# A change to a kernel

A Trainium2 kernel in Tile. Each change is traced through the code before it is run; then its result is given, and at the end why.

## The inputs

From the reference program:

~~~python
D_MODEL = 2048
BATCH = 1
SEQ = 256
DEPTH = 2
CHUNK = 64
Q_BLOCK = 128
D_MIX = D_MODEL
D_ATT = D_MIX // 2
D_SSM = D_MIX - D_ATT
N_HEADS = 8
HEAD_DV = D_ATT // N_HEADS
HEAD_DK = HEAD_DV // 2
SSM_GROUP = 16
N_GROUPS = D_SSM // SSM_GROUP
STATE = 64
N_BUCKETS = 32
MAX_DISTANCE = 128
EPS = 1e-6
NEG_INF = -1e30
D_IN = 4 * D_ATT + 2 * D_SSM
kernel_name = "hybrid_diffattn_s5_parallel_heads"
_drawn_inputs = setup_inputs
def setup_inputs(seed: int = 0) -> dict:
    key = jax.random.key(seed)
    ks = jax.random.split(key, 20)
    f32 = jnp.float32
    nrm = lambda k, shape, s: jax.random.normal(k, shape, f32) * s
    x = jax.random.normal(ks[0], (BATCH, SEQ, D_MODEL), f32)
    rel_bias = nrm(ks[1], (N_BUCKETS, N_HEADS), 0.1)
    pre_norm_g = 1.0 + nrm(ks[2], (DEPTH, D_MODEL), 0.02)
    post_norm_g = 1.0 + nrm(ks[3], (DEPTH, D_MODEL), 0.02)
    w_in = nrm(ks[4], (DEPTH, D_MODEL, D_IN), D_MODEL ** -0.5)
    lambda_q1 = nrm(ks[5], (DEPTH, HEAD_DK), 0.1)
    lambda_k1 = nrm(ks[6], (DEPTH, HEAD_DK), 0.1)
    lambda_q2 = nrm(ks[7], (DEPTH, HEAD_DK), 0.1)
    lambda_k2 = nrm(ks[8], (DEPTH, HEAD_DK), 0.1)
    subln_g = 1.0 + nrm(ks[9], (DEPTH, HEAD_DV), 0.02)
    ssm_a_re = -0.5 + nrm(ks[10], (DEPTH, N_GROUPS, STATE), 0.01)
    ssm_a_im = (math.pi * jnp.arange(STATE, dtype=f32))[None, None, :] + nrm(ks[11], (DEPTH, N_GROUPS, STATE), 0.01)
    ssm_log_dt = jax.random.uniform(ks[12], (DEPTH, N_GROUPS), f32, math.log(1e-3), math.log(1e-1))
    ssm_b_re = nrm(ks[13], (DEPTH, N_GROUPS, STATE, SSM_GROUP), (2 * SSM_GROUP) ** -0.5)
    ssm_b_im = nrm(ks[14], (DEPTH, N_GROUPS, STATE, SSM_GROUP), (2 * SSM_GROUP) ** -0.5)
    ssm_c_re = nrm(ks[15], (DEPTH, N_GROUPS, SSM_GROUP, STATE), (2 * STATE) ** -0.5)
    ssm_c_im = nrm(ks[16], (DEPTH, N_GROUPS, SSM_GROUP, STATE), (2 * STATE) ** -0.5)
    ssm_d = nrm(ks[17], (DEPTH, D_SSM), 1.0)
    w_glu = nrm(ks[18], (DEPTH, D_SSM, 2 * D_SSM), D_SSM ** -0.5)
    w_out = nrm(ks[19], (DEPTH, D_MIX, D_MODEL), D_MIX ** -0.5)
    return {"x": x, "rel_bias": rel_bias, "pre_norm_g": pre_norm_g, "post_norm_g": post_norm_g,
            "w_in": w_in, "lambda_q1": lambda_q1, "lambda_k1": lambda_k1,
            "lambda_q2": lambda_q2, "lambda_k2": lambda_k2, "subln_g": subln_g,
            "ssm_a_re": ssm_a_re, "ssm_a_im": ssm_a_im, "ssm_log_dt": ssm_log_dt,
            "ssm_b_re": ssm_b_re, "ssm_b_im": ssm_b_im, "ssm_c_re": ssm_c_re,
            "ssm_c_im": ssm_c_im, "ssm_d": ssm_d, "w_glu": w_glu, "w_out": w_out}
def setup_inputs(seed=0):
    import zlib
    import numpy as np
    out = dict(_drawn_inputs(seed))
    spreads = {}
    factors = {'subln_g': 2.802,
     'ssm_a_re': 8.0,
     'ssm_b_re': 3.039,
     'ssm_b_im': 3.097,
     'ssm_c_re': 3.063,
     'ssm_c_im': 3.01}
    for name, (base, spread) in spreads.items():
        noise = np.random.default_rng([zlib.crc32(name.encode()), seed]).standard_normal(out[name].shape)
        drawn = base * np.exp(spread * noise) if base else spread * noise
        out[name] = __import__('jax').numpy.asarray(drawn.astype(out[name].dtype))
    for name, factor in factors.items():
        out[name] = (out[name] * factor).astype(out[name].dtype)
    return out
~~~

## The kernel

This version passes the check below.

~~~python
import math
from collections import deque
from contextlib import ExitStack
import concourse.bass as bass
import concourse.tile as tile
from concourse import mybir
from concourse._compat import with_exitstack
from concourse.masks import make_identity
F32 = mybir.dt.float32
F32R = mybir.dt.float32r
I32 = mybir.dt.int32
AF = mybir.ActivationFunctionType
ALU = mybir.AluOpType
AX = mybir.AxisListType
DEPTH = 2
D = 2048
HEADS = 8
NPAIR = 32
EPS = 1e-6
NEG = -1e30
MAGIC = 12582912.0
SC = 70
Y0 = 76
GELU_C = math.sqrt(2.0 / math.pi)
BUCKET_STARTS = [0, 1, 2, 3, 4, 5, 6, 7, 8, 12, 16, 23, 32, 46, 64, 91]
COL = {"q": 0, "k": 1024, "v": 2048, "za": 3072, "u": 4096, "zs": 5120}
@with_exitstack
def hybrid_trunk(ctx: ExitStack, tc, x, rel_bias, pre_norm_g, post_norm_g, w_in, lambda_q1, lambda_k1,
                 lambda_q2, lambda_k2, subln_g, ssm_a_re, ssm_a_im, ssm_log_dt, ssm_b_re, ssm_b_im,
                 ssm_c_re, ssm_c_im, ssm_d, w_glu, w_out, onehot, out):
    nc = tc.nc
    V, A, P, G, SY = nc.vector, nc.scalar, nc.tensor, nc.gpsimd, nc.sync
    cp = ctx.enter_context(tc.tile_pool(name="cp", bufs=1))
    rp = ctx.enter_context(tc.tile_pool(name="rp", bufs=1))
    wp = ctx.enter_context(tc.tile_pool(name="wp", bufs=5))
    sp = ctx.enter_context(tc.tile_pool(name="sp", bufs=3))
    tp = ctx.enter_context(tc.tile_pool(name="tp", bufs=3))
    t5 = ctx.enter_context(tc.tile_pool(name="t5", bufs=2))
    ty = ctx.enter_context(tc.tile_pool(name="ty", bufs=1))
    scp = ctx.enter_context(tc.tile_pool(name="sc", bufs=1))
    st = ctx.enter_context(tc.tile_pool(name="st", bufs=2))
    pa = ctx.enter_context(tc.tile_pool(name="pa", bufs=4, space=bass.MemoryType.PSUM))
    pb = ctx.enter_context(tc.tile_pool(name="pb", bufs=4, space=bass.MemoryType.PSUM))
    dp = ctx.enter_context(tc.tile_pool(name="dp", bufs=1, space=bass.MemoryType.DRAM))
    def R(i, name, dt=F32):
        return rp.tile([128, 2048], dt, tag=f"r{i}", name=name)
    def side(name):
        return pb.tile([128, 512], F32, tag="side", name=name)
    def acc(name):
        return pa.tile([128, 512], F32, tag="acc", name=name)
    def tmp(name):
        return tp.tile([128, 256], F32, tag="tmp", name=name)
    def tmp5(name):
        return t5.tile([128, 512], F32, tag="tmp5", name=name)
    load = [0.0]
    pload = [0.0]
    def tpose(o, i, idn):
        P.transpose(o, i, idn)
        pload[0] += 0.85 * i.shape[0]
    def cost(o):
        n = 1
        for d in o.shape[1:]:
            n *= d
        load[0] += 68 + n / 0.96
        return 68 + n / 0.96
    def mm4(o, l, r, start, stop):
        n, m = r.shape[-1], l.shape[-1]
        pload[0] += max(4 * n, 512) / 2.4 / (128 // max(m, 32)) * (1.0 if m > 64 else 1.7)
        mm(o, l, r, start, stop)
    def mm(o, l, r, start, stop):
        P.matmul(o, lhsT=l, rhs=r, start=start, stop=stop, skip_group_check=True)
    def tt(o, a, b, op):
        V.tensor_tensor(o, a, b, op=op)
        return cost(o)
    def mul(o, a, b):
        return tt(o, a, b, ALU.mult)
    def stt(o, a, s, b, op0, op1):
        V.scalar_tensor_tensor(out=o, in0=a, scalar=s, in1=b, op0=op0, op1=op1)
        return cost(o)
    def ts(o, a, s1, s2, op0, op1=None):
        if op1 is None:
            V.tensor_scalar(o, a, s1, None, op0=op0)
        else:
            V.tensor_scalar(o, a, s1, s2, op0=op0, op1=op1)
        return cost(o)
    def act(o, i, f, **kw):
        A.activation(out=o, in_=i, func=f, **kw)
    ident = cp.tile([128, 128], F32, name="ident")
    ones = cp.tile([128, 128], F32, name="ones")
    eye16 = cp.tile([128, 16], F32, name="eye16")
    bias = cp.tile([128, HEADS, 256], F32, name="bias")
    prm = cp.tile([128, 50], F32, name="prm")
    apow = cp.tile([128, 2, 64, 4], F32, name="apow")
    a4s = cp.tile([128, 2, 64], F32, name="a4s")
    cf = cp.tile([128, 2, 64], F32, name="cf")
    nlam = cp.tile([128, 2], F32, name="nlam")
    rbc = cp.tile([128, 256], F32, name="rbc")
    rst = cp.tile([128, 2, 2], F32, name="rst")
    ssx = cp.tile([128, 2, 4], F32, name="ssx")
    sso = cp.tile([128, 2, 4], F32, name="sso")
    t0t = cp.tile([128, 8, 112], F32, name="t0t")
    t0 = cp.tile([128, 2, 4, 4, 32], F32, name="t0")
    tabs = dp.tile([128, 3072], F32, name="tabs")
    tab = dp.tile([8, 384], F32, name="tab")
    uds = dp.tile([128, 2048], F32, name="uds")
    xsave = dp.tile([256, D], F32, name="xsave")
    pre_g = [prm[:, 16 * l:16 * l + 16] for l in range(2)]
    dsk = [prm[:, 32 + 8 * l:40 + 8 * l] for l in range(2)]
    subg = [prm[:, 48 + l:49 + l] for l in range(2)]
    w_in_v = [w_in[l].rearrange("(k p) c -> p k c", p=128) for l in range(2)]
    w_glu_v = [w_glu[l].rearrange("(k p) c -> p k c", p=128) for l in range(2)]
    w_out_v = [w_out[l].rearrange("(k p) c -> p k c", p=128) for l in range(2)]
    chunks = []
    for l in range(DEPTH):
        chunks += [(l, "U4", n) for n in range(4)] + [(l, "u", b) for b in range(4, 8)]
        for seg in ("q", "k"):
            chunks += [(l, seg, b) for b in range(8)]
        for n in range(2):
            for seg in ("v", "za"):
                chunks += [(l, seg, 4 * n + j) for j in range(4)]
        for seg, n in (("zs", 8), ("glu", 8), ("out", 16)):
            chunks += [(l, seg, b) for b in range(n)]
    NCH = len(chunks)
    LAYER = NCH // DEPTH
    raw = {}
    split = {}
    def emit_dma(hs):
        if hs >= 2 * NCH:
            return
        l, seg, b = chunks[hs // 2]
        h = hs % 2
        t = wp.tile([128, 1024], F32, tag="raw", name="raw")
        raw[hs] = t
        if seg in ("u", "q", "k", "zs"):
            c0 = COL[seg] + 128 * b
            src = w_in_v[l][:, 8 * h:8 * h + 8, c0:c0 + 128]
        elif seg == "glu":
            c0 = 1024 * (1 - h) + 128 * b
            src = w_glu_v[l][:, :, c0:c0 + 128]
        elif seg == "U4":
            src = w_in_v[l][:, 4 * b + 2 * h:4 * b + 2 * h + 2, COL["u"]:COL["u"] + 512]
        elif seg == "out":
            k0, c0 = 4 * (b % 4) + 2 * h, 512 * (b // 4)
            src = w_out_v[l][:, k0:k0 + 2, c0:c0 + 512]
        else:
            k0, c0 = 4 * (b % 4) + 2 * h, COL[seg] + 512 * (b // 4)
            src = w_in_v[l][:, k0:k0 + 2, c0:c0 + 512]
        SY.dma_start(out=t.rearrange("p (k c) -> p k c", k=src.shape[1]), in_=src)
    weave = deque()
    def fill(budget):
        while budget > 0 and weave:
            try:
                budget -= next(weave[0])
            except StopIteration:
                weave.popleft()
    def emit_hi(hs):
        if hs >= 2 * NCH:
            return
        hi = sp.tile([128, 1024], F32R, tag="hi", name="hi")
        act(hi, raw[hs], AF.Copy)
        split[hs] = (hi, None)
    def emit_lo(hs, budget):
        if hs >= 2 * NCH:
            return
        src, hi = raw.pop(hs), split[hs][0]
        lo = sp.tile([128, 1024], F32R, tag="lo", name="lo")
        hf = hi.bitcast(F32)
        if weave and budget > 0:
            fill(budget / 3)
            for p in range(2):
                c = slice(512 * p, 512 * p + 512)
                tt(lo[:, c], src[:, c], hf[:, c], ALU.subtract)
                fill(budget / 3)
        else:
            tt(lo, src, hf, ALU.subtract)
        split[hs] = (hi, lo)
    def newton(o, v, n):
        y = st.tile([128, n], F32, tag=f"nwy{n}", name="nwy")
        h = st.tile([128, n], F32, tag=f"nwh{n}", name="nwh")
        ts(y.bitcast(I32), v.bitcast(I32), 1, None, ALU.logical_shift_right)
        ts(y.bitcast(I32), y.bitcast(I32), -1.0, float(0x5F3759DF), ALU.mult, ALU.add)
        for it in range(3):
            mul(h, y, y)
            mul(h, h, v)
            if it < 2:
                stt(y, h, -3.0, y, ALU.add, ALU.mult)
                ts(v, v, 0.25, None, ALU.mult)
            else:
                stt(o, h, -3.0, y, ALU.add, ALU.mult)
    S = {}
    gens = []
    starts = {}
    def at(hs, g):
        starts.setdefault(hs, []).append(g)
    def advance(todo):
        again = []
        for g in todo:
            try:
                if next(g) == "psum":
                    again.append(g)
            except StopIteration:
                gens.remove(g)
        return again
    def run_first(hs):
        gens.extend(starts.pop(hs, []))
        return advance(list(gens))
    def run_second(todo):
        while todo:
            todo = advance(todo)
    def until(key):
        while key not in S:
            yield
    def load_params():
        pt = R(7, "pt")
        A.dma_start(out=pt[0:32, 0:128], in_=pre_norm_g.rearrange("l (k p) -> (l k) p", p=128))
        A.dma_start(out=pt[32:48, 0:128], in_=ssm_d.rearrange("l (k p) -> (l k) p", p=128))
        A.dma_start(out=pt[48:50, 0:128], in_=subln_g)
        G.dma_start(out=pt[0:64, 128:256], in_=ssm_a_re.rearrange("l (m g) p -> (l m) (g p)", g=2))
        G.dma_start(out=pt[64:128, 128:256], in_=ssm_a_im.rearrange("l (m g) p -> (l m) (g p)", g=2))
        G.dma_start(out=pt[0:64, 256:258], in_=ssm_log_dt.rearrange("l (m g) -> (l m) g", g=2))
        bt = R(8, "bt0")
        G.dma_start(out=bt[0:32, 0:384], in_=onehot)
        G.dma_start(out=bt[0:32, 384:392], in_=rel_bias)
        for i, v in enumerate((lambda_q1, lambda_k1, lambda_q2, lambda_k2)):
            G.dma_start(out=bt[:, 512 + 128 * i:640 + 128 * i].rearrange("p (l d) -> p l d", l=2),
                        in_=v.unsqueeze(0).to_broadcast([128, 2, 64]))
        S["pt"], S["bt0"] = pt, bt
    def params_gen():
        pt, bt = S["pt"], S["bt0"]
        V.tensor_copy(pt[0:64, 384:512].rearrange("p (g q) -> p g q", g=2),
                      pt[0:64, 256:258].unsqueeze(2).to_broadcast([64, 2, 64]))
        V.tensor_reduce(out=eye16, in_=ident.rearrange("p (a c) -> p c a", a=8), axis=AX.X, op=ALU.add)
        yield
        yield "psum"
        ps = side("psp")
        tpose(ps[:, 0:128], pt[:, 128:256], ident)
        tpose(ps[:, 128:192], pt[0:64, 384:512], ident[0:64, 0:64])
        mm4(ps[0:8, 192:512], bt[0:32, 384:392], bt[0:32, 0:320], True, True)
        ps2 = side("psp2")
        mm4(ps2[0:8, 0:64], bt[0:32, 384:392], bt[0:32, 320:384], True, True)
        w = pt[:, 512:].rearrange("p (a c) -> p a c", c=64)
        names = {}
        def T(nm):
            names.setdefault(nm, len(names))
            return w[:, names[nm]]
        act(T("ar"), ps[:, 0:64], AF.Copy)
        act(T("ai"), ps[:, 64:128], AF.Copy)
        act(T("ld"), ps[:, 128:192], AF.Copy)
        act(bt[0:8, 1024:1344], ps[0:8, 192:512], AF.Copy)
        act(bt[0:8, 1344:1408], ps2[0:8, 0:64], AF.Copy)
        weave.append(params_ops(T, bt))
        SY.dma_start(out=tab, in_=bt[0:8, 1024:1408])
        yield
        SY.dma_start(out=tabs, in_=tab.rearrange("h r -> (h r)").unsqueeze(0).to_broadcast([128, 3072]))
        yield
        SY.dma_start(out=bias, in_=bass.AP(tensor=tabs.tensor, offset=tabs.offset + 127,
                                          ap=[[3071, 128], [384, 8], [1, 256]]))
        G.memset(bias[0:64, :, 192:256], NEG)
    def both(*gs):
        gs = list(gs)
        while gs:
            for g in list(gs):
                try:
                    yield next(g)
                except StopIteration:
                    gs.remove(g)
    def params_ops(T, bt):
        def exp_ops(o, xin):
            c, t, n, r, q = T("ec"), T("et"), T("en"), T("er"), T("eq")
            yield ts(c, xin, -87.0, 88.0, ALU.max, ALU.min)
            yield ts(t, c, 1.4426950408889634, MAGIC + 127.0, ALU.mult, ALU.add)
            yield ts(n, t, MAGIC + 127.0, None, ALU.subtract)
            yield stt(r, n, -0.693359375, c, ALU.mult, ALU.add)
            yield stt(r, n, 2.12194440e-4, r, ALU.mult, ALU.add)
            yield ts(q, r, 1.0 / 5040, 1.0 / 720, ALU.mult, ALU.add)
            yield mul(q, q, r)
            for k in (120.0, 24.0, 6.0, 2.0, 1.0):
                yield stt(q, q, 1.0 / k, r, ALU.add, ALU.mult)
            yield ts(t.bitcast(I32), t.bitcast(I32), 23, None, ALU.logical_shift_left)
            yield stt(o, q, 1.0, t, ALU.add, ALU.mult)
        yield from exp_ops(T("dt"), T("ld"))
        yield mul(T("xr"), T("dt"), T("ar"))
        yield mul(T("th"), T("dt"), T("ai"))
        def trig_ops():
            t, n, r, x2, s, c = T("tt"), T("tn"), T("tr"), T("x2"), T("sn"), T("cs")
            yield ts(t, T("th"), 1.0 / (2 * math.pi), MAGIC, ALU.mult, ALU.add)
            yield ts(n, t, MAGIC, None, ALU.subtract)
            yield stt(r, n, -6.28125, T("th"), ALU.mult, ALU.add)
            yield stt(r, n, -1.93500518798828125e-3, r, ALU.mult, ALU.add)
            yield stt(r, n, -3.01991598e-7, r, ALU.mult, ALU.add)
            yield ts(r, r, 0.5, None, ALU.mult)
            yield mul(x2, r, r)
            sc = [1.0 / 6227020800, -1.0 / 39916800, 1.0 / 362880, -1.0 / 5040, 1.0 / 120, -1.0 / 6]
            cc = [1.0 / 479001600, -1.0 / 3628800, 1.0 / 40320, -1.0 / 720, 1.0 / 24, -0.5]
            yield ts(s, x2, sc[0], sc[1], ALU.mult, ALU.add)
            yield ts(c, x2, cc[0], cc[1], ALU.mult, ALU.add)
            yield mul(s, s, x2)
            yield mul(c, c, x2)
            for k in range(2, 6):
                yield stt(s, s, sc[k], x2, ALU.add, ALU.mult)
                yield stt(c, c, cc[k], x2, ALU.add, ALU.mult)
            yield stt(s, s, 1.0, r, ALU.add, ALU.mult)
            yield ts(c, c, 1.0, None, ALU.add)
            yield stt(c, c, 2.0, s, ALU.mult, ALU.mult)
            yield mul(x2, s, s)
            yield ts(x2, x2, -2.0, 1.0, ALU.mult, ALU.add)
        yield from both(exp_ops(T("mag"), T("xr")), trig_ops())
        x2, c = T("x2"), T("cs")
        pr = [apow[:, 0, :, e] for e in range(4)]
        pi = [apow[:, 1, :, e] for e in range(4)]
        yield mul(pr[0], T("mag"), x2)
        yield mul(pi[0], T("mag"), c)
        def cf_ops():
            yield ts(T("nr"), pr[0], 1.0, None, ALU.subtract)
            yield mul(T("den"), T("ar"), T("ar"))
            yield mul(T("d2"), T("ai"), T("ai"))
            yield tt(T("den"), T("den"), T("d2"), ALU.add)
            V.reciprocal(out=T("den"), in_=T("den"))
            yield cost(T("den"))
            for o, p, q, op in ((0, T("nr"), pi[0], ALU.add), (1, pi[0], T("nr"), ALU.subtract)):
                yield mul(T("d2"), p, T("ar"))
                yield mul(T("d3"), q, T("ai"))
                yield tt(T("d2"), T("d2"), T("d3"), op)
                yield mul(cf[:, o], T("d2"), T("den"))
        def pow_ops():
            for e, s, o in ((1, 0, 0), (2, 1, 0), (3, 1, 1)):
                yield mul(T("p2"), pr[s], pr[o])
                yield mul(T("p3"), pi[s], pi[o])
                yield tt(pr[e], T("p2"), T("p3"), ALU.subtract)
                yield mul(T("p2"), pr[s], pi[o])
                yield mul(T("p3"), pi[s], pr[o])
                yield tt(pi[e], T("p2"), T("p3"), ALU.add)
        yield from both(cf_ops(), pow_ops())
        V.tensor_copy(a4s[:, 1], pi[3])
        yield ts(a4s[:, 0], pi[3], -1.0, None, ALU.mult)
        S["pw"] = True
        lm = bt[:, 1536:1792].rearrange("p (a b) -> p a b", a=2)
        for j in range(2):
            yield mul(lm[:, j], bt[:, 512 + 256 * j:640 + 256 * j], bt[:, 640 + 256 * j:768 + 256 * j])
        le = bt[:, 1792:1796]
        V.tensor_reduce(out=le, in_=bt[:, 1536:1792].rearrange("p (a d) -> p a d", d=64), axis=AX.X, op=ALU.add)
        yield 300
        act(le, le, AF.Exp)
        for l in range(2):
            lam_init = 0.8 - 0.6 * math.exp(-0.3 * l)
            yield stt(nlam[:, l:l + 1], le[:, 2 + l:3 + l], -lam_init, le[:, l:l + 1], ALU.add, ALU.subtract)
        S["params"] = True
    def prep_gen(l, slots, w_first):
        K = f"{l}"
        cslot, wslots, gslots = slots
        bt = R(2, "bt")
        cn = R(cslot, "cn")
        cm = R(4, "cm")
        G.memset(cm, 0.0)
        bv = bt[:, 0:1024].rearrange("p (a m c) -> p a m c", a=2, m=NPAIR)
        for a, src in enumerate((ssm_b_re, ssm_b_im)):
            SY.dma_start(out=bv[:, a], in_=src[l].rearrange("(m g) p c -> (g p) m c", g=2))
        cd = cn.rearrange("p (a b d q) -> p a b d q", a=2, b=8, d=2)
        for a, src in enumerate((ssm_c_re, ssm_c_im)):
            for d in range(2):
                SY.dma_start(out=cd[:, a, :, d], in_=src[l].rearrange("(b g) c p -> (g c) b p", g=8))
        for _ in range(4):
            yield
        cv = cn.rearrange("p (a b q) -> p a b q", a=2, b=8)
        cmv = cm.rearrange("p (m a q) -> p m a q", m=NPAIR, a=2)
        ccv = bt[:, 1024:2048].rearrange("p (a m c) -> p a m c", a=2, m=NPAIR)
        for a in range(2):
            for hb in range(2):
                yield "psum"
                ps = side("psc")
                for j in range(4):
                    tpose(ps[:, 128 * j:128 * j + 128], cv[:, a, 4 * hb + j], ident)
                yield
                psv = ps.rearrange("p (m g c) -> p m g c", g=2, c=16)
                for d in range(2):
                    rows = slice(64 * d, 64 * d + 64)
                    act(cmv[rows, 16 * hb:16 * hb + 16, a, 16 * d:16 * d + 16], psv[rows, :, d], AF.Copy,
                        scale=1.0 if a == 0 else -1.0)
                    act(ccv[rows, a, 16 * hb:16 * hb + 16], psv[rows, :, d], AF.Copy)
        yield from until("pw")
        while l and not S["zfree"]:
            yield
        if l == 0:
            zb = rp.tile([128, 4096], F32, tag="big", name="zb")
            zt = [zb[:, 0:2048], zb[:, 2048:4096]]
        else:
            zt = [R(5, "z0"), R(6, "z1")]
        tcn = R(cslot, "ztmp")
        weave.append(z_ops(l, bv, zt, tcn))
        if not w_first:
            weave.append(g_ops(l, ccv, tcn, gslots))
        yield from until("z" + K)
        yield "psum"
        ps = side("pst")
        zv = [z.rearrange("p (a m q) -> p a m q", a=2, m=16) for z in zt]
        for b in range(8):
            for a in range(2):
                for q in range(4):
                    m = 4 * b + q
                    mm4(ps[32 * q:32 * q + 32, 64 * b:64 * b + 64], cmv[:, m, a], zv[m // 16][:, a, m % 16],
                       a == 0, a == 1)
        yield
        act(t0t[:, :, 0:64], ps.rearrange("p (b q) -> p b q", b=8), AF.Copy)
        yield
        dd = tcn[:, 896:1024].rearrange("p (b c) -> p b c", b=8)
        mul(dd, eye16.unsqueeze(1).to_broadcast([128, 8, 16]), dsk[l].unsqueeze(2).to_broadcast([128, 8, 16]))
        tt(t0t[:, :, 48:64], t0t[:, :, 48:64], dd, ALU.add)
        S["cmfree" + K] = True
        if not w_first:
            yield from until("g" + K)
        wi = []
        while l and not S["wfree"]:
            yield
        for b in range(8):
            if b % 4 == 0:
                wi.append(R(wslots[b // 4], "wi"))
            yield "psum"
            ps = side("psw")
            for pp in range(2):
                m = 4 * b + 2 * pp
                for a in range(2):
                    tpose(ps[:, 128 * (2 * pp + a):128 * (2 * pp + a) + 128],
                          zt[m // 16][:, 1024 * a + 64 * (m % 16):1024 * a + 64 * (m % 16) + 128], ident)
            yield
            psv = ps.rearrange("p (h a g q) -> p h a g q", h=2, a=2, g=2)
            wv = wi[b // 4].rearrange("p (b h r a q) -> p b h r a q", b=4, h=2, r=2, a=2)[:, b % 4]
            for r in range(2):
                for g in range(2):
                    act(wv[64 * g:64 * g + 64, :, r], psv[64 * r:64 * r + 64, :, :, g], AF.Copy)
        S["wi" + K] = [w.rearrange("p (b i q) -> p b i q", b=4, i=8) for w in wi]
        if w_first:
            weave.append(g_ops(l, ccv, tcn, gslots))
        yield
    def z_ops(l, bv, zt, tcn):
        cfl = [cf[:, a, 32 * l:32 * l + 32] for a in range(2)]
        apl = [apow[:, a, 32 * l:32 * l + 32, :] for a in range(2)]
        for hf in range(2):
            zv = zt[hf].rearrange("p (a m e c) -> p a m e c", a=2, m=16, e=4)
            zl = zv[:, :, :, 3]
            ms = slice(16 * hf, 16 * hf + 16)
            br, bi = bv[:, 0, ms], bv[:, 1, ms]
            cr = cfl[0][:, ms].unsqueeze(2).to_broadcast([128, 16, 16])
            ci = cfl[1][:, ms].unsqueeze(2).to_broadcast([128, 16, 16])
            t = tcn[:, 0:256].rearrange("p (m c) -> p m c", c=16)
            yield mul(zl[:, 0], br, cr)
            yield mul(t, bi, ci)
            yield tt(zl[:, 0], zl[:, 0], t, ALU.subtract)
            yield mul(zl[:, 1], bi, cr)
            yield mul(t, br, ci)
            yield tt(zl[:, 1], zl[:, 1], t, ALU.add)
            z0 = [zl[:, a].unsqueeze(2).to_broadcast([128, 16, 3, 16]) for a in range(2)]
            ap = [apl[a][:, ms, 0:3][:, :, ::-1].unsqueeze(3).to_broadcast([128, 16, 3, 16]) for a in range(2)]
            t = tcn[:, 0:768].rearrange("p (m e c) -> p m e c", e=3, c=16)
            yield mul(zv[:, 0, :, 0:3], z0[0], ap[0])
            yield mul(t, z0[1], ap[1])
            yield tt(zv[:, 0, :, 0:3], zv[:, 0, :, 0:3], t, ALU.subtract)
            yield mul(zv[:, 1, :, 0:3], z0[1], ap[0])
            yield mul(t, z0[0], ap[1])
            yield tt(zv[:, 1, :, 0:3], zv[:, 1, :, 0:3], t, ALU.add)
        S[f"z{l}"] = True
    def g_ops(l, ccv, tcn, gslots):
        while f"cmfree{l}" not in S:
            yield 100
        apl = [apow[:, a, 32 * l:32 * l + 32, :] for a in range(2)]
        gs = []
        for hf in range(2):
            gc = R(gslots[hf], "gc")
            gv = gc.rearrange("p (m a e c) -> p m a e c", m=16, a=2, e=4)
            ms = slice(16 * hf, 16 * hf + 16)
            cc = [ccv[:, a, ms].unsqueeze(2).to_broadcast([128, 16, 4, 16]) for a in range(2)]
            ap = [apl[a][:, ms].unsqueeze(3).to_broadcast([128, 16, 4, 16]) for a in range(2)]
            tg = tcn[:, 1024:2048].rearrange("p (m e c) -> p m e c", e=4, c=16)
            yield mul(gv[:, :, 0], cc[0], ap[0])
            yield mul(tg, cc[1], ap[1])
            yield tt(gv[:, :, 0], gv[:, :, 0], tg, ALU.subtract)
            yield mul(gv[:, :, 1], cc[0], ap[1])
            yield mul(tg, cc[1], ap[0])
            yield stt(gv[:, :, 1], gv[:, :, 1], -1.0, tg, ALU.mult, ALU.subtract)
            gs.append(gc)
        S[f"gc{l}"] = gs
        S[f"g{l}"] = True
    def build(l, n):
        xt = S["xt"]
        for j in range(2):
            ps = side("psx")
            for i in range(2):
                k = 4 * n + 2 * j + i
                for t in range(2):
                    tpose(ps[:, 256 * i + 128 * t:256 * i + 128 * t + 128],
                                xt[t][:, 128 * k:128 * k + 128], ident)
            for i in range(2):
                k = 4 * n + 2 * j + i
                pv = ps[:, 256 * i:256 * i + 256]
                act(S["hthi"][:, k], pv, AF.Copy, scale=pre_g[l][:, k:k + 1])
                stt(S["htlo"][:, k], pv, pre_g[l][:, k:k + 1], S["hthi"].bitcast(F32)[:, k], ALU.mult, ALU.subtract)
    def rstd_gen(l):
        xt = S["xt"]
        for n in range(4):
            for t in range(2):
                j = tmp5("junk")
                act(j, xt[t][:, 512 * n:512 * n + 512], AF.Square, accum_out=ssx[:, t, n:n + 1])
            yield
        v = st.tile([128, 2], F32, tag="nv", name="nv")
        V.tensor_reduce(out=v, in_=ssx, axis=AX.X, op=ALU.add)
        ts(v, v, 1.0 / D, EPS, ALU.mult, ALU.add)
        newton(rst[:, 0], v, 2)
        ts(rst[:, 1], rst[:, 0], -0.0625, None, ALU.mult)
        ts(rst[:, 0], rst[:, 0], -0.125, None, ALU.mult)
        dg = tmp("dg")
        for t in range(2):
            ts(dg[:, 128 * t:128 * t + 128], ident, rst[:, 0, t:t + 1], None, ALU.mult)
        yield
        yield "psum"
        ps = side("psr")
        mm4(ps[:, 0:256], ones, dg, True, True)
        act(rbc, ps[:, 0:256], AF.Copy)
        yield
    def u_store(b0):
        cut = lambda t: t.rearrange("p (m b c) -> p m (b c)", m=4, b=8)[:, :, 64 * b0:64 * b0 + 256]
        SY.dma_start(out=cut(uds), in_=cut(S["u"]))
    def u_load(b0):
        src = uds.rearrange("(q g n) (m r) -> g m n q r", q=4, g=2, m=4)
        dst = S["U"].rearrange("p (q b) c -> p q (b c)", q=4)
        c = slice(64 * b0, 64 * b0 + 256)
        for g in range(2):
            for m in range(4):
                r = 64 * g + 16 * m
                SY.dma_start(out=dst[r:r + 16, :, c], in_=src[g, m, :, :, c])
    def s_gen(l):
        yield from until(f"wi{l}")
        H = rp.tile([128, 2, NPAIR, 64], F32, tag="big", name="H")
        S["H"] = H
        G.memset(H[:, :, :, 0:1], 0.0)
        U = S["U"]
        for b in range(8):
            while b >= 4 and not S["u2"]:
                yield
            yield "psum"
            ps = side("pss")
            wi = S[f"wi{l}"][b // 4]
            for q in range(4):
                for a in range(2):
                    for g in range(2):
                        rows = slice(64 * g, 64 * g + 64)
                        c = 256 * a + 64 * q
                        mm4(ps[rows, c:c + 64], wi[rows, b % 4, 2 * q + a], U[rows, 8 * q + b], True, True)
            yield
            psv = ps.rearrange("p (a q c) -> p a q c", a=2, q=4)
            act(H[:, :, 4 * b:4 * b + 4, 1:64], psv[:, :, :, 0:63], AF.Copy)
        yield
        weave.append(scan_ops(l))
    def scan_ops(l):
        H = S["H"]
        ar = apow[:, 0, 32 * l:32 * l + 32, 3].unsqueeze(1).to_broadcast([128, 2, 32])
        ai = a4s[:, :, 32 * l:32 * l + 32]
        for s in range(2, 64):
            t1 = scp.tile([128, 2, 32], F32, tag="sc1", name="sc1")
            t2 = scp.tile([128, 2, 32], F32, tag="sc2", name="sc2")
            yield mul(t1, H[:, :, :, s - 1], ar) + SC
            yield mul(t2, H[:, ::-1, :, s - 1], ai)
            yield tt(t1, t1, H[:, :, :, s], ALU.add) + SC
            yield tt(H[:, :, :, s], t1, t2, ALU.add) + SC
        S[f"h{l}"] = True
    def y_gen(l, j):
        assert f"h{l}" in S
        if j == 0:
            S["G"] = R(0, "gm")
            G.memset(S["G"], 0.0)
        H, U, gm = S["H"], S["U"], S["G"]
        for k in range(2):
            b = 2 * j + k
            gc = S[f"gc{l}"][b // 4].rearrange("p (m c) -> p m c", c=16)[:, 32 * (b % 4):32 * (b % 4) + 32]
            gmv = gm[:, 1024 * k:1024 * k + 1024].rearrange("p (m c) -> p m c", c=32)
            for g in range(2):
                rows = slice(64 * g, 64 * g + 64)
                act(gmv[rows, :, 16 * g:16 * g + 16], gc[rows], AF.Copy)
        yield "psum"
        yield "psum"
        pw = []
        for k in range(2):
            pw.append(side("psu"))
            for i in range(4):
                tpose(pw[k][0:64, 128 * i:128 * i + 128], t0t[:, 2 * j + k, 48 - 16 * i:112 - 16 * i], ident)
        yield
        for k in range(2):
            psv = pw[k].rearrange("p (i q g c) -> p i q g c", i=4, g=2, c=16)
            tv = t0[:, k].rearrange("p q i c -> p i q c")
            for g in range(2):
                act(tv[64 * g:64 * g + 64, :, :, 16 * g:16 * g + 16], psv[0:64, :, :, g], AF.Copy)
        yield "psum"
        py = side("psy")
        for q in range(4):
            for a in range(3):
                for k in range(2):
                    b = 2 * j + k
                    po = py[64 * k:64 * k + 64, 128 * q:128 * q + 128]
                    if a < 2:
                        c = 1024 * k + 256 * q + 128 * a
                        mm4(po, H[:, a, 4 * b + q], gm[:, c:c + 128], a == 0, False)
                    else:
                        mm4(po, U[:, 8 * q + b], t0[:, k, q].rearrange("p i c -> p (i c)"), False, True)
        yield
        yt = ty.tile([128, 1024], F32, tag="y", name="y")
        y, sq = yt[:, 0:512], yt[:, 512:1024]
        pv = py.rearrange("p (q i c) -> p i q c", q=4, i=4)
        cut = lambda t: t.rearrange("p (i q c) -> p i q c", q=4, i=4)
        act(cut(y), pv, AF.Copy)
        act(cut(sq), pv, AF.Square, scale=math.sqrt(0.044715))
        stt(sq, sq, 1.0, y, ALU.add, ALU.mult)
        yield
        act(sq, sq, AF.Tanh, scale=GELU_C)
        stt(y, sq, 1.0, y, ALU.add, ALU.mult)
        if j == 0:
            S["ghi"], S["glo"] = R(5, "ghi", F32R), R(6, "glo", F32R)
        yield
        yield "psum"
        pg = side("psg")
        for i in range(4):
            tpose(pg[:, 128 * i:128 * i + 128], y[:, 128 * i:128 * i + 128], ident)
        yield
        hv = S["ghi"].rearrange("p (b c i) -> p i b c", b=8, i=4)[:, :, 2 * j:2 * j + 2]
        lv = S["glo"].rearrange("p (b c i) -> p i b c", b=8, i=4)[:, :, 2 * j:2 * j + 2]
        yv = pg.rearrange("p (i b c) -> p i b c", i=4, b=2)
        act(hv, yv, AF.Copy)
        tt(lv, yv, hv.bitcast(F32), ALU.subtract)
        S[f"y{l}{j}"] = True
    BLK = (slice(256, 384), slice(0, 256))
    def soft_gen(l, h):
        q, k = S["q"], S["k"]
        if h == 0:
            S["att"] = R(2, "att")
            S["as"] = st.tile([128, 2, 16], F32, tag="as", name="as")
        w_ = S["att"][:, 384 * (h % 4):384 * (h % 4) + 384]
        e_ = S["att"][:, 1536:1920]
        s1 = S["as"]
        yield "psum"
        lg = [side("lga"), side("lgb")]
        for o, t in ((0, 1), (256, 0)):
            n = 128 * t + 128
            for m in range(2):
                rows = slice(64 * m, 64 * m + 64)
                mm4(lg[m][:, o:o + n], q[rows, 256 * h + 128 * t:256 * h + 128 * t + 128], k[rows, 256 * h:256 * h + n], True, True)
        yield
        mx = st.tile([128, 4], F32, tag="mx", name="mx")
        sm = st.tile([128, 4], F32, tag="sm", name="sm")
        for m, p in enumerate((w_, e_)):
            for b, bb in enumerate((slice(128, 256), slice(0, 256))):
                V.tensor_tensor_reduce(out=p[:, BLK[b]], in0=lg[m][:, BLK[b]], in1=bias[:, h, bb], op0=ALU.add,
                                       op1=ALU.max, scale=1.0, scalar=-3e38, accum_out=mx[:, 2 * m + b:2 * m + b + 1])
                cost(p[:, BLK[b]])
        ts(mx, mx, -1.0, None, ALU.mult)
        for m, p in enumerate((w_, e_)):
            for b in range(2):
                j = 2 * m + b
                act(p[:, BLK[b]], p[:, BLK[b]], AF.Exp, bias=mx[:, j:j + 1], accum_out=sm[:, j:j + 1])
        yield
        rc = st.tile([128, 4], F32, tag="rc", name="rc")
        V.reciprocal(out=rc, in_=sm)
        V.tensor_copy(s1[:, 0, 2 * h:2 * h + 2], rc[:, 0:2])
        cc = st.tile([128, 2], F32, tag="cc", name="cc")
        stt(cc, sm[:, 0:2], nlam[:, l:l + 1], rc[:, 2:4], ALU.mult, ALU.mult)
        for b in range(2):
            stt(w_[:, BLK[b]], e_[:, BLK[b]], cc[:, b:b + 1], w_[:, BLK[b]], ALU.mult, ALU.add)
    def pv_gen(l, h):
        v, za, s1 = S["v"], S["za"], S["as"]
        w_ = S["att"][:, 384 * (h % 4):384 * (h % 4) + 384]
        yield "psum"
        ps = side("pwt")
        for j in range(3):
            tpose(ps[:, 128 * j:128 * j + 128], w_[:, 128 * j:128 * j + 128], ident)
        yield
        wt = scp.tile([128, 384], F32, tag="wt", name="wt")
        act(wt, ps[:, 0:384], AF.Copy)
        yield "psum"
        po = side("po")
        vv = v.rearrange("p (t c) -> p t c", t=2)[:, :, 128 * h:128 * h + 128]
        mm4(po[:, 0:128], wt[:, 256:384], vv[:, 0], True, True)
        mm4(po[:, 128:256], wt[:, 0:128], vv[:, 0], True, False)
        mm4(po[:, 128:256], wt[:, 128:256], vv[:, 1], False, True)
        yield
        for b in range(2):
            j = tmp("junk")
            act(j[:, 0:128], po[:, 128 * b:128 * b + 128], AF.Square, accum_out=s1[:, 1, 2 * h + b:2 * h + b + 1])
        zv = za.rearrange("p (t c) -> p t c", t=2)[:, :, 128 * h:128 * h + 128]
        mul(zv, zv, po[:, 0:256].rearrange("p (t c) -> p t c", t=2))
        S[f"att{l}{h}"] = True
        if h % 4 == 3:
            w = slice(2 * (h - 3), 2 * (h - 3) + 8)
            a = st.tile([128, 8], F32, tag="a8", name="a8")
            sc = st.tile([128, 8], F32, tag=f"scal{h // 4}", name="scal")
            yield
            mul(a, s1[:, 1, w], s1[:, 0, w])
            stt(a, a, 1.0 / 128, s1[:, 0, w], ALU.mult, ALU.mult)
            ts(a, a, EPS, None, ALU.add)
            newton(sc, a, 8)
            yield
            lam_init = 0.8 - 0.6 * math.exp(-0.3 * l)
            stt(sc, sc, -0.125 * (1.0 - lam_init), s1[:, 0, w], ALU.mult, ALU.mult)
            mul(sc.rearrange("p (h t) -> p h t", t=2), sc.rearrange("p (h t) -> p h t", t=2),
                rst[:, 1].unsqueeze(1).to_broadcast([128, 4, 2]))
            S[f"scal{l}{h // 4}"] = sc
    def attfin_gen(l, h):
        yield from until(f"scal{l}{h // 4}")
        sc = S[f"scal{l}{h // 4}"]
        za = S["za"]
        for t in range(2):
            c = slice(1024 * t + 128 * h, 1024 * t + 128 * h + 128)
            act(za[:, c], za[:, c], AF.Copy, scale=sc[:, 2 * (h % 4) + t:2 * (h % 4) + t + 1])
        yield
        yield "psum"
        ps = side("psf")
        for t in range(2):
            tpose(ps[:, 128 * t:128 * t + 128], za[:, 1024 * t + 128 * h:1024 * t + 128 * h + 128], ident)
        yield
        act(S["mxhi"][:, h], ps[:, 0:256], AF.Copy, scale=subg[l])
        stt(S["mxlo"][:, h], ps[:, 0:256], subg[l], S["mxhi"].bitcast(F32)[:, h], ALU.mult, ALU.subtract)
        yield
    def evac(l, seg, b, ac):
        if seg in ("U4", "u"):
            for j, a in enumerate(ac):
                bb = j if seg == "U4" else b
                o = S["u"].rearrange("p (m b c) -> p b c m", m=4, b=8)[:, bb]
                mul(o, a[:, 0:256].rearrange("p (c m) -> p c m", m=4),
                    rbc.rearrange("p (c m) -> p c m", m=4))
        elif seg in ("q", "k"):
            stt(S[seg][:, 256 * b:256 * b + 256], ac[0][:, 0:256], 0.125 if seg == "q" else 1.0, rbc, ALU.mult, ALU.mult)
        elif seg == "v":
            for t in range(2):
                c0 = 1024 * t + 512 * (b // 4)
                act(S["v"][:, c0:c0 + 512], ac[t], AF.Copy, scale=rst[:, 0, t:t + 1])
        elif seg == "za":
            th = []
            for t in range(2):
                th.append(tmp5("th"))
                act(th[t], ac[t], AF.Tanh, scale=rst[:, 1, t:t + 1])
            yield
            for t in range(2):
                c0 = 1024 * t + 512 * (b // 4)
                stt(S["za"][:, c0:c0 + 512], th[t], 1.0, ac[t], ALU.add, ALU.mult)
        elif seg == "zs":
            z = tmp("z")
            th = tmp("thz")
            mul(z, ac[0][:, 0:256], rbc)
            act(th, z, AF.Tanh, scale=0.5)
            yield
            stt(S["zs"][:, 256 * b:256 * b + 256], th, 1.0, z, ALU.add, ALU.mult)
        elif seg == "glu":
            th = tmp("thg")
            act(th, ac[0][:, 0:256], AF.Tanh, scale=0.25)
            yield
            stt(th, th, 1.0, S["zs"][:, 256 * b:256 * b + 256], ALU.add, ALU.mult)
            stt(th, ac[0][:, 256:512], 0.125, th, ALU.mult, ALU.mult)
            act(S["mxhi"][:, 8 + b], th, AF.Copy)
            yield
            tt(S["mxlo"][:, 8 + b], th, S["mxhi"].bitcast(F32)[:, 8 + b], ALU.subtract)
        elif seg == "out":
            n = b // 4
            for t in range(2):
                j = tmp5("junk")
                act(j, ac[t], AF.Square, accum_out=sso[:, t, n:n + 1])
                stt(S["mg"][:, t, 512 * n:512 * n + 512], ac[t], -0.125, S["pg"][:, 512 * n:512 * n + 512], ALU.mult, ALU.mult)
        yield
    def main(hs):
        i, h = divmod(hs, 2)
        l, seg, b = chunks[i]
        hi, lo = split[hs]
        if seg == "U4":
            if i % LAYER == 0 and h == 0:
                S["acc"] = [acc(f"ac{j}") for j in range(4)]
            hv = hi.rearrange("p (k c) -> p k c", k=2)
            lv = lo.rearrange("p (k c) -> p k c", k=2)
            def one(kk, j):
                k = 4 * b + 2 * h + kk
                o = S["acc"][j][:, 0:256]
                c = slice(128 * j, 128 * j + 128)
                mm(o, hv[:, kk, c], S["hthi"][:, k], k == 0, False)
                mm(o, hv[:, kk, c], S["htlo"][:, k], False, False)
                mm(o, lv[:, kk, c], S["hthi"][:, k], False, k == 15)
            if b == 3 and h == 1:
                for j in range(4):
                    for kk in range(2):
                        one(kk, j)
            else:
                for kk in range(2):
                    for j in range(4):
                        one(kk, j)
            done = b == 3 and h == 1
        elif seg in ("u", "q", "k", "zs"):
            if h == 0:
                S["acc"] = [acc("ac")]
            o = S["acc"][0][:, 0:256]
            hv = hi.rearrange("p (k c) -> p k c", k=8)
            lv = lo.rearrange("p (k c) -> p k c", k=8)
            for kk in range(8):
                k = 8 * h + kk
                mm(o, hv[:, kk], S["hthi"][:, k], k == 0, False)
                mm(o, hv[:, kk], S["htlo"][:, k], False, False)
                mm(o, lv[:, kk], S["hthi"][:, k], False, k == 15)
            done = h == 1
        elif seg == "glu":
            if h == 0:
                S["acc"] = [acc("acg")]
            o = S["acc"][0][:, 256 * h:256 * h + 256]
            hv = hi.rearrange("p (k c) -> p k c", k=8)
            lv = lo.rearrange("p (k c) -> p k c", k=8)
            gh = S["ghi"].rearrange("p (b c) -> p b c", b=8)
            gl = S["glo"].rearrange("p (b c) -> p b c", b=8)
            for k in range(8):
                mm(o, hv[:, k], gh[:, k], k == 0, False)
                mm(o, hv[:, k], gl[:, k], False, False)
                mm(o, lv[:, k], gh[:, k], False, k == 7)
            done = h == 1
        else:
            if b % 4 == 0 and h == 0:
                S["acc"] = [acc("ac0"), acc("ac1")]
            hv = hi.rearrange("p (k c) -> p k c", k=2)
            lv = lo.rearrange("p (k c) -> p k c", k=2)
            ah, al = (S["mxhi"], S["mxlo"]) if seg == "out" else (S["hthi"], S["htlo"])
            for kk in range(2):
                k = 4 * (b % 4) + 2 * h + kk
                for t in range(2):
                    o = S["acc"][t]
                    c = slice(128 * t, 128 * t + 128)
                    mm(o, ah[:, k, c], hv[:, kk], k == 0, False)
                    mm(o, ah[:, k, c], lv[:, kk], False, False)
                    mm(o, al[:, k, c], hv[:, kk], False, k == 15)
            done = b % 4 == 3 and h == 1
        if done:
            S["done"] = evac(l, seg, b, S["acc"])
    def finish_layer(l, n):
        xt, mg = S["xt"], S["mg"]
        if n == 0:
            v = st.tile([128, 2], F32, tag="nv", name="nv")
            S["rs2"] = st.tile([128, 2], F32, tag="rs2", name="rs2")
            V.tensor_reduce(out=v, in_=sso, axis=AX.X, op=ALU.add)
            ts(v, v, 1.0 / D, EPS, ALU.mult, ALU.add)
            newton(S["rs2"], v, 2)
        c = slice(512 * n, 512 * n + 512)
        for t in range(2):
            stt(xt[t][:, c], mg[:, t, c], S["rs2"][:, t:t + 1], xt[t][:, c], ALU.mult, ALU.add)
            dst = out[0] if l == DEPTH - 1 else xsave
            SY.dma_start(out=dst[128 * t:128 * t + 128, c], in_=xt[t][:, c])
    def hooks(l, s):
        if s == 1 + l:
            at(cur[0], rstd_gen(l))
        if s == 8:
            S["u"] = R(0, "u")
        if s == 17:
            S["q"] = R(5, "q")
            S["k"] = R(6, "k")
        if s == 48:
            S["v"] = R(7, "v")
            S["za"] = R(1, "za")
        if s == 81:
            S["zs"] = R((3, 8)[l], "zs")
        if s == 96:
            S["mxhi"] = rp.tile([128, 16, 256], F32R, tag="hthi", name="mxhi")
            S["mxlo"] = rp.tile([128, 16, 256], F32R, tag="htlo", name="mxlo")
        if s == 104:
            S["pg"] = R(7, "pg")
            SY.dma_start(out=S["pg"], in_=post_norm_g[l].unsqueeze(0).to_broadcast([128, D]))
        if s == 112:
            S["mg"] = rp.tile([128, 2, D], F32, tag="big", name="mg")
        if s == 96 and l + 1 < DEPTH:
            at(cur[0], prep_gen(l + 1, (8, (8, 2), (4, 3)), False))
        if s == 124:
            S["xt"] = [R(0, "xt0"), R(1, "xt1")]
            for t in range(2):
                src = x[0] if l == 0 else xsave
                SY.dma_start(out=S["xt"][t], in_=src[128 * t:128 * t + 128])
        if s in (9, 17):
            u_store(0 if s == 9 else 4)
        if s in (10, 18):
            u_load(0 if s == 10 else 4)
        if s == 15:
            at(cur[0], s_gen(l))
        S["u2"] = s >= 20
        S["zfree"] = s >= 113
        S["wfree"] = l > 0
        for h in range(8):
            if s == (52 + 2 * h if h < 4 else 65 + 2 * (h - 4)):
                at(cur[0], soft_gen(l, h))
            if s == (63 + h if h < 4 else 79 + h - 4):
                at(cur[0], pv_gen(l, h))
        for j in range(4):
            if s == Y0 + 4 * j:
                at(cur[0], y_gen(l, j))
        for h in range(8):
            if s == 96 + h:
                at(cur[0], attfin_gen(l, h))
    def warm(n):
        w = acc("warm")
        for _ in range(n):
            mm(w[:, 0:128], ones, ones, True, True)
    cur = [0]
    BUD = 2500.0
    with tc.manual_schedule():
        V.memset(ones, 1.0)
        make_identity(nc, ident)
        S["xt"] = [R(0, "xt0"), R(1, "xt1")]
        def load_x(n):
            for t in range(2):
                SY.dma_start(out=S["xt"][t][:, 512 * n:512 * n + 512], in_=x[0, 128 * t:128 * t + 128, 512 * n:512 * n + 512])
        load_params()
        load_x(0)
        emit_dma(0)
        emit_dma(1)
        load_x(1)
        emit_dma(2)
        emit_dma(3)
        load_x(2)
        emit_dma(4)
        load_x(3)
        G.memset(t0t, 0.0)
        G.memset(t0, 0.0)
        S["U"] = cp.tile([128, NPAIR, 64], F32, name="U")
        warm(8)
        ps = side("psg")
        P.transpose(ps[:, 0:50], S["pt"][0:50, 0:128], ident[0:50, 0:50])
        act(prm, ps[:, 0:50], AF.Copy)
        at(0, params_gen())
        at(2, prep_gen(0, (3, (1, 7), (4, 8)), True))
        S["done"] = None
        bal = 0.0
        for hs in range(2 * NCH):
            cur[0] = hs
            i, h = divmod(hs, 2)
            l, s = divmod(hs, 2 * LAYER)
            load[0] = pload[0] = 0.0
            if s == 0:
                if S["done"] is not None:
                    for _ in S["done"]:
                        pass
                    S["done"] = None
                S["hthi"] = rp.tile([128, 16, 256], F32R, tag="hthi", name="hthi")
                S["htlo"] = rp.tile([128, 16, 256], F32R, tag="htlo", name="htlo")
                if l:
                    warm(8)
                    emit_hi(hs + 2)
                    finish_layer(l - 1, 0)
                build(l, 0)
                if l:
                    finish_layer(l - 1, 1)
                if hs == 0:
                    for j in range(2):
                        emit_hi(j)
                        emit_lo(j, 0)
                    emit_dma(5)
            emit_dma(hs + 6)
            if S["done"] is not None:
                gens.insert(0, S["done"])
                S["done"] = None
            hooks(l, s)
            if hs + 2 not in split:
                emit_hi(hs + 2)
            if l and s in (1, 3):
                finish_layer(l - 1, (s + 3) // 2)
            todo = run_first(hs)
            bal = min(bal, 1500.0) + BUD + pload[0] - load[0] - 1130
            load[0] = 0.0
            emit_lo(hs + 2, 0 if s >= 140 or s < 5 else bal)
            bal -= max(0.0, load[0] - 1130)
            main(hs)
            pload[0] = 0.0
            run_second(todo)
            bal += pload[0]
            if s in (0, 2, 4):
                build(l, s // 2 + 1)
        for _ in S["done"]:
            pass
        for n in range(4):
            finish_layer(DEPTH - 1, n)
        assert not gens and not weave and not starts, (gens, weave, starts)
_INS = ["x", "rel_bias", "pre_norm_g", "post_norm_g", "w_in", "lambda_q1", "lambda_k1", "lambda_q2", "lambda_k2",
        "subln_g", "ssm_a_re", "ssm_a_im", "ssm_log_dt", "ssm_b_re", "ssm_b_im", "ssm_c_re", "ssm_c_im", "ssm_d",
        "w_glu", "w_out"]
_OUTS = [((1, 256, 2048), "float32")]
def _onehot(np):
    o = np.zeros((32, 384), np.float32)
    for r in range(383):
        rel = r - 255
        n = abs(rel)
        b = max(i for i, s in enumerate(BUCKET_STARTS) if s <= n)
        o[b + (16 if rel > 0 else 0), r] = 1.0
    return o
def kernel(**inputs):
    import numpy as _np
    import concourse.bacc as _bacc
    import concourse.tile as _tile
    from concourse import mybir as _mybir
    from concourse.bass_utils import run_bass_kernel_spmd as _run
    nc = _bacc.Bacc("TRN2", target_bir_lowering=False, num_devices=1)
    arrays, args = {}, []
    for name in _INS:
        a = _np.ascontiguousarray(inputs[name])
        arrays[f"in_{name}_dram"] = a
        args.append(nc.dram_tensor(f"in_{name}_dram", a.shape, _mybir.dt.from_np(a.dtype), kind="ExternalInput").ap())
    a = _onehot(_np)
    arrays["in_onehot_dram"] = a
    args.append(nc.dram_tensor("in_onehot_dram", a.shape, _mybir.dt.from_np(a.dtype), kind="ExternalInput").ap())
    for i, (shape, dtype) in enumerate(_OUTS):
        dt = _mybir.dt.from_np(_np.dtype(dtype))
        args.append(nc.dram_tensor(f"out_{i}_dram", shape, dt, kind="ExternalOutput").ap())
    with _tile.TileContext(nc) as tc:
        hybrid_trunk(tc, *args)
    r = _run(nc, [arrays], core_ids=[0])
    return r.results[0]["out_0_dram"]
~~~

## The check

Each version is built for the chip and then run in the instruction-level simulator with its race detector on. The run must end, and the outputs must be finite and agree with the reference within bounds. A version can fail by a data race, a semaphore race, a deadlock, NaN or inf, wrong values, a read of memory that it has not written, or a refusal by the build. The simulator fills memory that was never written with NaN and refuses most reads of bytes that still belong to an earlier tile. Tile gives a tile its slot at its first write; tiles of one tag take their slots in the order in which the code first writes them, while other ready work may be reordered; a deadlock over slots is found when the kernel is built.

## Change 1, to the kernel above

~~~diff
--- before.py
+++ after.py
@@ -20,7 +20,7 @@
 NEG = -1e30
 MAGIC = 12582912.0
 SC = 70
-Y0 = 76
+Y0 = 80
 GELU_C = math.sqrt(2.0 / math.pi)
 BUCKET_STARTS = [0, 1, 2, 3, 4, 5, 6, 7, 8, 12, 16, 23, 32, 46, 64, 91]
 COL = {"q": 0, "k": 1024, "v": 2048, "za": 3072, "u": 4096, "zs": 5120}
@@ -893,7 +893,7 @@
         for _ in range(n):
             mm(w[:, 0:128], ones, ones, True, True)
     cur = [0]
-    BUD = 2500.0
+    BUD = 2400.0
     with tc.manual_schedule():
         V.memset(ones, 1.0)
         make_identity(nc, ident)
~~~

### Trace

1. The hunks.
- `Y0 = 76` becomes `Y0 = 80`. `hooks` uses it in `if s == Y0 + 4 * j: at(cur[0], y_gen(l, j))`. It moves the writes of `gm` (r0), `t0`, the `side` PSUM tiles, the `y` tile, and `ghi`/`glo` (tags r5, r6).
- `BUD = 2500.0` becomes `2400.0`. It changes how many woven Vector operations `fill` emits per half chunk, and so when `S["h{l}"]` is set.

2. The half-chunk map for one layer is U4 4, u 4, q 8, k 8, v/za 16, zs 8, glu 8 and out 16. That is 72 chunks and 144 values of `s`. U4 takes 0-7, u 8-15, q 16-31, k 32-47, v/za 48-79, zs 80-95, glu 96-111 and out 112-143. The four `y_gen` calls now start at 80, 84, 88 and 92, where they were 76, 80, 84 and 88.

3. Does the scan still end before `assert f"h{l}" in S`? The balance gains `BUD + pload[0] - load[0] - 1130`, so the base share falls from 1370 to 1270 per half chunk. Roughly 75 useful half chunks in layer 0 lose about 7500 units, and four extra ones return about 5080 plus their `pload`. The scan is 62 steps of about 750, so about 46500. Parameters, z and g add about 40000, against about 95000 of base share plus the PE credits. The total appears to fit, but the exact margin depends on `load` and the cap at 1500. This stays a small risk of a build-time assertion.

4. Do the `side` slots (4 buffers) hold at the new overlap? At s=80, `pv_gen` of head 4 takes `po`, head 5 takes `pwt`, and `y_gen` 0 takes two `psu`: four tiles. Head 4's previous `pwt` is read by `act(wt, ...)` in `run_first(80)`, before them in program order. At s=81 the first pass reads all four, then `po`, `pwt` and `psy` follow. At s=84 there are `psg` and two `psu`. No slot request waits on a later reader, so this closes.

5. Reuse of r0, r5 and r6: `S["G"] = R(0, "gm")` follows `u`, last used by the stores near 17. `q` and `k` are last read by `soft_gen` of head 7, started at 65 + 6 = 71. `ghi` and `glo` are first written at 85, so the old tiles are finished. `gc` in r8 is read by the first pass of j=3 at 92, before `prep_gen(1)` takes `R(8, "cn")` at 96. Closed.

6. How many half chunks does one `y_gen` need? With start n:
- n: `gm` copies, `yield "psum"` twice, transposes into `psu`, plain yield.
- n+1: `t0` copies, `"psum"`, the `py` matmuls, plain yield.
- n+2: `y` and `sq`, yield.
- n+3: tanh, gelu product, yield.
- n+4: the first pass only reaches `yield "psum"`; `run_second` makes the `pg` transposes, then plain yield.
- n+5: `act(hv, yv, AF.Copy)` and `tt(lv, yv, hv.bitcast(F32), ALU.subtract)`.

7. Are all columns of `ghi` written when the glu matmuls begin? For j=0, start 80 gives the write at 85, blocks 0 and 1. For j=1 it is 89, blocks 2 and 3. For j=2 it is 93, blocks 4 and 5. For j=3, start 92 gives the write at 97, blocks 6 and 7 (`2 * j:2 * j + 2`). Before the change this last write was at 93.

8. `main(96)` is glu, b=0, h=0. It runs `mm(o, hv[:, k], gh[:, k], k == 0, False)` and the `gl` matmul for k = 0..7. At k=6 it reads `ghi` columns 1536-1791, and at k=7 columns 1792-2047. The loop runs `run_first`, `emit_lo`, `main(hs)`, `run_second(todo)`. At hs 96, `y_gen` 3 has not even transposed `y` into `pg`, and the copies come in `run_first(97)`.

9. Could a scheduler or a generator wait repair the order? The glu branch has no `until` on `S["y{l}{j}"]`; that key is set and never read. Tile derives dependencies from accesses in program order, so the later write becomes a write after this read, not its producer. `S["ghi"]` exists, so no missing-key error stops the build.

10. What do the bytes hold? In layer 0, r5 was `q`, which was fully written by its eight evacuations. The `ghi` tile has the slot since 85, but its last 512 columns carry bytes of `q` at 96, likewise `glo` with `k`. The simulator refuses such a read.

11. Weighing: the read of `ghi` blocks 6 and 7 at layer 0, s=96, happens on every schedule. The scan assertion of step 3 is only possible. The forecast is a refused read of bytes never written in the new tile, before any output value exists.

Verdict before the run: it reads memory that it has not written, or goes out of bounds (chance of passing: 3 in 100).

### Result

The version read memory that it had not written, or went out of bounds.

~~~text
RuntimeError: Attempt to read data for sbuf tensor ghi_3786 (id: 506) accessed memory that's potentially conflicting with
  - q_1007 (line 46, id: 108)
~~~

## Trying a fix

Steps 6 to 10 found this fault: `ghi_3786` is the r5 tile, and its blocks 6 and 7 still belong to `q_1007` when `main(96)` reads them, because `y_gen` 3 starts at 92 and evacuates at 97. A repair must start it by 91.

~~~diff
--- before.py
+++ after.py
@@ -884,5 +884,5 @@
                 at(cur[0], pv_gen(l, h))
         for j in range(4):
-            if s == Y0 + 4 * j:
+            if s == min(Y0 + 4 * j, 91):
                 at(cur[0], y_gen(l, j))
         for h in range(8):
~~~

Starts become 80, 84, 88 and 91, so the last `ghi` and `glo` writes come in `run_first(96)`, before `main(96)`, in both layers. The failing build already passed the scan assertion with first start 80, which stays. The last two generators overlap more, but `y` is transposed at 92 and its tile reused at 93, `gm` is free after 89, and the `side` tiles are read one half chunk later. A small shift of layer 1's woven budget is the remaining risk. Chance of passing: 93 in 100.

The patched version passed the check.

The run confirms that the patch cures the order fault; the patched version was not run on a chip. It gives up one half chunk of the fourth start's delay and lets the last two `y_gen` calls overlap more. "A repair must start it by 91" is too strong: a stage of `y_gen` merged into an earlier one, or the glu chunks placed later, would also trace the last writes before the read (neither was run). No run tested `BUD = 2400.0` alone, so that line is not proven by itself.

## Why change 1 failed

The deciding rule is that a read traced before its producer gets no dependency on it. It comes from the description of Tile's tracking, and the code has no wait on `S["y{l}{j}"]` that would move the read. Before the change, `Y0 = 76` protected these lines: the last write was traced at 93. A chip would be harmed too (not run): by the code, the matmuls multiply stale `q` and `k` bytes into the glu sums.

The trace in hindsight. The forecast was right and by the true cause. Steps 7 and 8 decided it and hold, resting on step 6's count of half chunks; step 10 foretold which tile's bytes would lie under the read. Step 3 left open whether the scan assertion would fire. It did not: the failing version reached the simulator, and the patched version keeps `BUD = 2400.0` and the first start at 80, and passed.

To carry over. When start points of staged generators are moved in a hand-ordered schedule, add each generator's full latency to its last start and compare that with the first consumer, especially where the consumer has no wait on the completion key.
